# A change to a kernel

A Trainium2 kernel in Tile for eight cores. Each change is traced through the code before it is run; then its result is given, and at the end why.

## The inputs

From the reference program:

~~~python
D_MODEL = 1024
BATCH = 1
SEQ = 1024
DEPTH = 2
FOX_HEADS = 8
FOX_HEAD_DIM = 64
FOX_WIDTH = FOX_HEADS * FOX_HEAD_DIM
RET_HEADS = 4
RET_HEAD_DIM = 128
RET_WIDTH = RET_HEADS * RET_HEAD_DIM
MIX_WIDTH = FOX_WIDTH + RET_WIDTH
IN_COLS = 3 * FOX_WIDTH + FOX_HEADS + 4 * RET_WIDTH
D_FF = 4 * D_MODEL
Q_BLOCK = 128
RET_CHUNK = 128
ROPE_BASE = 10000.0
LN_EPS = 1e-5
GN_EPS = 1e-5
DEEPNORM_ALPHA = (2 * DEPTH) ** 0.25
DEEPNORM_BETA = (8 * DEPTH) ** -0.25
kernel_name = "fox_retention_hybrid_deepnorm"
SPLITS = [FOX_WIDTH, 2 * FOX_WIDTH, 3 * FOX_WIDTH, 3 * FOX_WIDTH + FOX_HEADS,
          3 * FOX_WIDTH + FOX_HEADS + RET_WIDTH, 3 * FOX_WIDTH + FOX_HEADS + 2 * RET_WIDTH,
          3 * FOX_WIDTH + FOX_HEADS + 3 * RET_WIDTH]
_drawn_inputs = setup_float32
def setup_float32(seed: int = 0) -> dict:
    key = jax.random.key(0)
    ks = jax.random.split(key, 12)
    f32 = jnp.float32
    x = jax.random.normal(ks[0], (BATCH, SEQ, D_MODEL), f32)
    w_in = jax.random.normal(ks[1], (DEPTH, D_MODEL, IN_COLS), f32) * D_MODEL ** -0.5
    col = jnp.arange(IN_COLS)
    is_value = (((col >= SPLITS[1]) & (col < SPLITS[2]))
                | ((col >= SPLITS[5]) & (col < SPLITS[6])))
    w_in = w_in * jnp.where(is_value, DEEPNORM_BETA, 1.0).astype(f32)
    w_out = jax.random.normal(ks[2], (DEPTH, MIX_WIDTH, D_MODEL), f32) * (MIX_WIDTH ** -0.5 * DEEPNORM_BETA)
    w_ff1 = jax.random.normal(ks[3], (DEPTH, D_MODEL, D_FF), f32) * (D_MODEL ** -0.5 * DEEPNORM_BETA)
    w_ff2 = jax.random.normal(ks[4], (DEPTH, D_FF, D_MODEL), f32) * (D_FF ** -0.5 * DEEPNORM_BETA)
    ln1_g = 1.0 + 0.02 * jax.random.normal(ks[5], (DEPTH, D_MODEL), f32)
    ln1_b = 0.02 * jax.random.normal(ks[6], (DEPTH, D_MODEL), f32)
    ln2_g = 1.0 + 0.02 * jax.random.normal(ks[7], (DEPTH, D_MODEL), f32)
    ln2_b = 0.02 * jax.random.normal(ks[8], (DEPTH, D_MODEL), f32)
    b_forget = jax.random.uniform(ks[9], (DEPTH, FOX_HEADS), f32, 1.0, 5.0)
    ret_gn_g = 1.0 + 0.02 * jax.random.normal(ks[10], (DEPTH, RET_HEADS, RET_HEAD_DIM), f32)
    return {"x": x, "w_in": w_in, "w_out": w_out, "w_ff1": w_ff1, "w_ff2": w_ff2,
            "ln1_g": ln1_g, "ln1_b": ln1_b, "ln2_g": ln2_g, "ln2_b": ln2_b,
            "b_forget": b_forget, "ret_gn_g": ret_gn_g}
def setup_float32(seed=0):
    import zlib
    import numpy as np
    out = dict(_drawn_inputs(seed))
    spreads = {}
    factors = {'ret_gn_g': 8.0}
    for name, (base, spread) in spreads.items():
        noise = np.random.default_rng([zlib.crc32(name.encode()), seed]).standard_normal(out[name].shape)
        drawn = base * np.exp(spread * noise) if base else spread * noise
        out[name] = __import__('jax').numpy.asarray(drawn.astype(out[name].dtype))
    for name, factor in factors.items():
        out[name] = (out[name] * factor).astype(out[name].dtype)
    return out
def setup_inputs():
    return {k: jnp.asarray(v).astype(jnp.bfloat16) for k, v in setup_float32(0).items()}
~~~

## The kernel

This version passes the check below.

~~~python
import ml_dtypes
import numpy as np
import concourse.bass as bass
from concourse import mybir
from concourse.libnrt import PhysicalAddress
from concourse.replica_groups import get_dma_mask_from_physical, logical_to_physical_core_id
BF = mybir.dt.bfloat16
F32 = mybir.dt.float32
ALU = mybir.AluOpType
ACT = mybir.ActivationFunctionType
AX = mybir.AxisListType
G = [list(range(8))]
ALPHA = 4.0 ** 0.25
EPS = 1e-5
CORD = (0, 2, 1, 3)
KORD = (0, 1, 4, 5, 2, 3, 6, 7)
CORES = ("core_a", "core_b", "hbm")
def input_shard_spec():
    return {"x": (None, CORES, None)}
def _tables():
    inv = 10000.0 ** (-np.arange(64, dtype=np.float64) / 64)
    t = np.arange(1024, dtype=np.float64)
    ang = t[:, None] * inv[None, :]
    rope = np.concatenate([np.cos(ang), np.cos(ang), -np.sin(ang), np.sin(ang)], 1)
    lg = np.log(1.0 - 2.0 ** (-5.0 - np.arange(4)))[None, :]
    dec = np.concatenate([np.exp(lg * t[:, None]), np.exp(-lg * t[:, None]) * 128.0 ** -0.5], 1)
    return rope.reshape(8, 128, 256).astype(ml_dtypes.bfloat16), dec.reshape(8, 128, 8).astype(np.float32)
def kernel(tc, ins, outs):
    nc = tc.nc
    out = outs[0]
    bf = ml_dtypes.bfloat16
    i128 = np.arange(128)
    rope_t, dec_t = _tables()
    tab_d = nc.inline_tensor(rope_t, name="rope_tab")
    dec_d = nc.inline_tensor(dec_t, name="decay_tab")
    sq = np.zeros((4, 128, 128), np.float32)
    sq[0] = np.eye(128)
    sq[3] = ALPHA * np.eye(128)
    sq[1] = np.where(i128[None, :] > i128[:, None], -1e30, 0.0)
    sq[2] = (i128[:, None] <= i128[None, :]).astype(np.float32)
    sq_d = nc.inline_tensor(sq.astype(bf), name="sq_tab")
    tri_d = nc.inline_tensor(
        np.stack([sq[2], np.ones((128, 128), np.float32)]), name="tri_tab")
    from contextlib import ExitStack
    with ExitStack() as es:
        cst = es.enter_context(tc.tile_pool(name="cst", bufs=1))
        wp = es.enter_context(tc.tile_pool(name="wp", bufs=1))
        ffp = es.enter_context(tc.tile_pool(name="ffp", bufs=9))
        act = es.enter_context(tc.tile_pool(name="act", bufs=1))
        wk = es.enter_context(tc.tile_pool(name="wk", bufs=2))
        sm = es.enter_context(tc.tile_pool(name="sm", bufs=4))
        ps = es.enter_context(tc.tile_pool(name="ps", bufs=4, space=bass.MemoryType.PSUM))
        big = es.enter_context(tc.tile_pool(name="big", bufs=2, space=bass.MemoryType.PSUM))
        es.enter_context(tc.manual_schedule(engines={mybir.EngineType.PE, mybir.EngineType.SP, mybir.EngineType.Activation, mybir.EngineType.DVE}))
        x_nat = act.tile([128, 1024], BF, name="Sm")
        nc.sync.dma_start(out=x_nat[:], in_=ins["x"][0])
        pid = nc.sync.partition_id()
        def mm(o, a, b, start, stop):
            nc.tensor.matmul(o, a, b, start=start, stop=stop, skip_group_check=True)
        DEP = mybir.DependencyInfo(mybir.DependencyClass.Sync, mybir.DependencyReason.DATA)
        def after(inst, prior):
            tc.add_manual_dep(inst.ins, prior.ins.name, DEP, reason="stream order")
        stream = []
        depth = [4]
        def wdma(out, in_, first=None):
            i = nc.sync.dma_start(out=out, in_=in_)
            if first is not None:
                after(i, first)
            if len(stream) >= 18:
                after(i, stream[-depth[0]])
            stream.append(i)
            return i
        identt = cst.tile([128, 128], BF, name="identt")
        ident = identt[:]
        nc.scalar.dma_start(out=ident, in_=sq_d[0])
        nc.scalar.preload_act_table_set("natural_log_exp_and_others")
        wz = cst.tile([128, 512], BF, name="wz")
        nc.vector.memset(wz[:], 0.0)
        def load_vf(l):
            w = ins["w_in"]
            wvf = wp.tile([128, 8, 129], BF, name="wvf")
            def cols(start, n):
                return w[l, :, bass.ds(start, n)].rearrange("(k p) n -> p k n", p=128)
            wdma(wvf[:, :, 0:64], cols(pid * 64 + 1024, 64))
            wdma(wvf[:, :, 65:129], cols(pid * 64 + 2568, 64))
            wdma(wvf[:, :, 64:65], cols(pid + 1536, 1))
            return wvf
        def load_qk(l, first=None):
            w = ins["w_in"]
            wqk = wp.tile([128, 8, 128], BF, name="wqk")
            def part(a, b):
                for i in range(2):
                    wdma(wqk[:, a:b, i * 64:i * 64 + 64],
                         w[l, a * 128:b * 128, bass.ds(pid * 64 + 512 * i, 64)].rearrange("(k p) n -> p k n", p=128), xevs[0] if xevs and l == 0 else None)
            part(0, 2 if l == 0 else 8)
            return wqk, part
        def load_rqk(l, between=lambda k: None):
            w = ins["w_in"]
            wrqk = [wp.tile([128, 1024], BF, name=f"wrqk{k}") for k in range(8)]
            for k in range(8):
                wdma(wrqk[k][:], w[l, k * 128:(k + 1) * 128, 1544:2568])
                between(k)
            return wrqk
        def load_rg(l):
            wrg = wp.tile([128, 8, 512], BF, name="wrg")
            for c in range(4):
                wdma(wrg[:, c * 2:c * 2 + 2, :], ins["w_in"][l, c * 256:(c + 1) * 256, 3080:3592].rearrange("(k p) n -> p k n", p=128))
            return wrg
        def lnload(i):
            nme = ("ln1_g", "ln1_b", "ln2_g", "ln2_b")[i]
            nc.sync.dma_start(out=lnrow[i * 16:(i + 1) * 16, :], in_=ins[nme][:, :].rearrange("l (k p) -> (l k) p", p=128))
        def load_out(l):
            gn = wp.tile([128, 512], BF, name="gn")
            wdma(gn[:], ins["ret_gn_g"][l].rearrange("h d -> (h d)").unsqueeze(0).to_broadcast([128, 512]))
            wo = [wp.tile([128, 1024], BF, name=f"wo{k}") for k in range(8)]
            for k in range(8 if l else 5):
                wdma(wo[k][:], ins["w_out"][l, k * 128:(k + 1) * 128, :])
                if l == 0 and k < 4:
                    lnload(k)
            return wo, gn
        def load_w1(l, c, first=None):
            t = ffp.tile([128, 8, 512], BF, name="wff")
            for h in range(4):
                wdma(t[:, 2 * h:2 * h + 2, :], ins["w_ff1"][l, h * 256:(h + 1) * 256, c * 512:(c + 1) * 512].rearrange("(k p) n -> p k n", p=128),
                     first if h == 0 else None)
            return t
        def load_w2(l, c):
            t = ffp.tile([128, 4, 1024], BF, name="wff")
            for h in range(4):
                r = c * 512 + h * 128
                wdma(t[:, h, :], ins["w_ff2"][l, r:r + 128, :])
            return t
        qa = cst.tile([128, 1024], BF, name="qa")
        ka = cst.tile([128, 1024], BF, name="ka")
        epst = cst.tile([128, 1], F32, name="epst")
        nc.gpsimd.memset(epst[:], EPS)
        nc.vector.memset(qa[64:128, :], 0.0)
        nc.vector.memset(qa[64:67, :], 1.0)
        nc.vector.memset(ka[64:128, :], 0.0)
        nc.vector.memset(ka[96:97, :], 1.0)
        tab = cst.tile([128, 256], BF, name="tab")
        dec = cst.tile([128, 8], F32, name="dec")
        rtab = cst.tile([128, 2, 8, 128], BF, name="rtab")
        lfp = [cst.tile([128, 16], F32, name=f"lfp{i}") for i in range(4)]
        for t in lfp:
            nc.gpsimd.memset(t[:], 0.0)
        xevs = []
        wvf = load_vf(0)
        wqk, qk_part = load_qk(0)
        bfg = cst.tile([128, 2], BF, name="bfg")
        for l in range(2):
            wdma(bfg[:, l:l + 1], ins["b_forget"][l:l + 1, bass.ds(pid, 1)].to_broadcast([128, 1]))
        nc.sync.dma_start(out=dec[:], in_=dec_d[bass.ds(pid, 1)].rearrange("a p f -> p (a f)"))
        def warm(n):
            t = big.tile([128, 1024], F32, name="big")
            for _ in range(n):
                mm(t[:, 0:512], wz[:, 0:128], wz[:], True, True)
        warm(5)
        xT = [wk.tile([128, 2, 128], BF, name=f"xT{c}") for c in range(4)]
        for c in range(4):
            tp = ps.tile([128, 2, 128], BF, name="ps")
            for j in range(2):
                nc.tensor.transpose(tp[:, j, :], x_nat[:, (c * 2 + j) * 128:(c * 2 + j + 1) * 128], ident)
            xev = (nc.vector.tensor_copy if c % 2 == 0 else nc.scalar.copy)(xT[c][:], tp[:])
        warm(9)
        cs = cst.tile([128, 3, 128], BF, name="cs")
        maskneg, mask01, identa = (cs[:, i, :] for i in range(3))
        tri = cst.tile([128, 2, 128], F32, name="tri")
        lnrow = cst.tile([64, 128], BF, name="lnrow")
        xevs.append(xev)
        qk_part(2, 4)
        qk_part(4, 8)
        nc.sync.dma_start(out=tab[:], in_=tab_d[bass.ds(pid, 1)].rearrange("a p f -> p (a f)"))
        def small(k):
            if k == 0:
                nc.sync.dma_start(out=tri[:], in_=tri_d[:].rearrange("a p f -> p a f"))
            elif k == 3:
                wdma(cs[:], sq_d[1:4].rearrange("a p f -> p a f"))
        wrqk = load_rqk(0, small)
        wrg = load_rg(0)
        wo, gn = load_out(0)
        half = pid % 2
        w1h, w2h = [], []
        def load_w1h(c, first=None, split=4):
            t = ffp.tile([128, 8, 512], BF, name="wff")
            def part(a, b, first):
                for h in range(a, b):
                    wdma(t[:, 2 * h:2 * h + 2, :], ins["w_ff1"][0, h * 256:(h + 1) * 256, bass.ds(half * 2048 + c * 512, 512)].rearrange("(k p) n -> p k n", p=128),
                         first if h == a else None)
            part(0, split, first)
            w1h.append(t)
            return lambda first: part(split, 4, first)
        def load_w2h(c):
            t = ffp.tile([128, 4, 1024], BF, name="wff")
            for h in range(4):
                wdma(t[:, h, :], ins["w_ff2"][0, bass.ds(half * 2048 + c * 512 + h * 128, 128), :])
            w2h.append(t)
        w1, w2 = [], []
        lnp = cst.tile([128, 64], F32, name="lnp")
        class Rows:
            def __init__(self, rest=True):
                h = big.tile([128, 1024], F32, name="big")
                self.parts = [h[:, 0:512]]
                if rest:
                    self.add_rest()
            def add_rest(self):
                self.parts += [ps.tile([128, n], F32, name="ps")[:] for n in (384, 128)]
            def cols(self, a, n):
                if a < 512:
                    return self.parts[0][:, a:a + n]
                if a < 896:
                    return self.parts[1][:, a - 512:a - 512 + n]
                return self.parts[2][:, a - 896:a - 896 + n]
        def ln_moments(y, todo):
            st = new_stats()
            for i in todo:
                nc.vector.bn_stats(st[:, i, :], y.parts[i])
            mv = sm.tile([128, 2], F32, name="lnmv")
            nc.vector.bn_aggr(mv[:], st[:].rearrange("p a b -> p (a b)"))
            return mv
        def ln_rstd(mv):
            rstd = sm.tile([128, 1], F32, name="lnr")
            nc.scalar.activation(rstd[:], mv[:, 1:2], ACT.Ln, bias=epst[:])
            nc.scalar.activation(rstd[:], rstd[:], ACT.Exp, scale=-0.5)
            return rstd
        def new_stats():
            return sm.tile([128, 3, 6], F32, name="lnst")
        def ln_T(y, gi, bi):
            mv = ln_moments(y, (0, 1, 2))
            negm = sm.tile([128, 1], F32, name="lnn")
            nc.vector.tensor_scalar(negm[:], mv[:, 0:1], -1.0, None, ALU.mult)
            xc = [wk.tile([128, 256], BF, name=f"xh{c}") for c in range(4)]
            nc.vector.tensor_scalar(xc[0][:], y.cols(0, 256), negm[:], None, ALU.add)
            rstd = ln_rstd(mv)
            diag = wk.tile([128, 128], BF, name="diag")
            nc.vector.tensor_scalar(diag[:], ident, rstd[:], None, ALU.mult)
            nc.vector.tensor_scalar(xc[1][:], y.cols(256, 256), negm[:], None, ALU.add)
            for c, a, n in ((2, 0, 256), (3, 0, 128), (3, 128, 128)):
                nc.scalar.activation(xc[c][:, a:a + n], y.cols(c * 256 + a, n), ACT.Identity, bias=negm[:])
            warm(6)
            xo = [wk.tile([128, 2, 128], BF, name=f"xT{c}") for c in range(4)]
            for c in CORD:
                tp = ps.tile([128, 2, 128], F32, name="ps")
                for j in range(2):
                    mm(tp[:, j, :], xc[c][:, j * 128:(j + 1) * 128], diag[:], j == 0, j == 1)
                for j in range(2):
                    k = c * 2 + j
                    if c >= 2:
                        nc.scalar.activation(xo[c][:, j, :], tp[:, j, :], ACT.Identity,
                                             bias=lnp[:, bi + k:bi + k + 1], scale=lnp[:, gi + k:gi + k + 1])
                    else:
                        nc.vector.tensor_scalar(xo[c][:, j, :], tp[:, j, :], lnp[:, gi + k:gi + k + 1],
                                                lnp[:, bi + k:bi + k + 1], ALU.mult, ALU.add)
            return xo
        def residual(y, xt, ks=range(8)):
            for k in ks:
                mm(y.cols(k * 128, 128), xt[k // 2][:, k % 2, :], identa, k in (0, 4, 7), False)
        for l in range(2):
            xg = [act.tile([128, 8, 2, 128], BF, name=f"xg{c}") for c in range(4)]
            rcv = act.tile([128, 8, 384], BF, name="rcv")
            rrecv = act.tile([128, 8, 64], BF, name="rrecv")
            frecv = act.tile([128, 8, 64], BF, name="frecv")
            ccs = ExitStack()
            cc = ccs.enter_context(tc.collective(
                replica_groups=G, alternate_barrier_sems=True, shared_outs=[t[:] for t in (*xg, rcv, rrecv, frecv)], sems=7))
            def a2a(n, dst, src):
                inc = cc.remote_dma_broadcast_einops(dst[:], src[:], remote_sem=cc.sems[n], rearrange="R p S f -> S p R f")
                cc.wait_inc(cc.sems[n], inc, acquire=[dst[:]])
            for c in CORD if l else range(4):
                inc = cc.remote_dma_broadcast_einops(
                    xg[c][:], xT[c][:], remote_sem=cc.sems[c], repeat="R p k f -> S p R k f")
                cc.wait_inc(cc.sems[c], inc, acquire=[xg[c][:]])
            if l == 1:
                depth[0] = 3
                w1 += [load_w1(1, c, cc.triggers[-1]) for c in range(8)]
                w2 += [load_w2(1, 0)]
                depth[0] = 4
            rs = [act.tile([128, 512], BF, name=f"rs{h}") for h in range(2)]
            rot = act.tile([128, 4, 128], BF, name="rot0")
            snd = act.tile([128, 8, 384], BF, name="snd")
            s4 = snd[:].rearrange("p (h two) c -> p h two c", two=2)
            rp = []
            def rqk(ks):
                if not rp:
                    if l == 0:
                        rp.extend(ps.tile([128, 512], F32, name="ps")[:] for _ in range(2))
                    else:
                        rpt = big.tile([128, 1024], F32, name="big")
                        rp.extend(rpt[:, h * 512:(h + 1) * 512] for h in range(2))
                for k in ks:
                    for h in range(2):
                        mm(rp[h], xT[k // 2][:, k % 2, :], wrqk[k][:, h * 512:(h + 1) * 512], k == 0, k == 7)
            def rope_evac():
                for h in (1, 0):
                    nc.scalar.copy(rs[h][:], rp[h])
            v3 = lambda t: t.rearrange("p (g d) -> p g d", d=128)
            rt = [act.tile([128, 512], BF, name=f"rt{i}") for i in range(4)]
            def rope_sin(h, e):
                sin, sv, tv = rtab[:, 1, 4 * h:4 * h + 4, :], v3(rs[h][:]), v3(rt[2 * h + 1][:])
                e.tensor_tensor(tv[:, :, 0:64], sv[:, :, 64:128], sin[:, :, 0:64], ALU.mult)
                e.tensor_tensor(tv[:, :, 64:128], sv[:, :, 0:64], sin[:, :, 64:128], ALU.mult)
            def rope_cos(h, e):
                e.tensor_tensor(v3(rt[2 * h][:]), v3(rs[h][:]), rtab[:, 0, 4 * h:4 * h + 4, :], ALU.mult)
            def rope_add(h):
                nc.vector.tensor_tensor(rot[:] if h == 0 else s4[:, :, 0, 256:384], v3(rt[2 * h][:]), v3(rt[2 * h + 1][:]), ALU.add)
            def rope_T():
                rtp = ps.tile([128, 4, 2, 128], BF, name="ps")
                for h in range(2):
                    for g in range(4):
                        nc.tensor.transpose(rtp[:, g, h, :], rot[:, g, :] if h == 0 else s4[:, g, 0, 256:384], ident)
                return rtp
            def rope_send(rtp):
                nc.vector.tensor_copy(s4[:, :, 0, 0:256], rtp[:].rearrange("p g h d -> p g (h d)"))
                nc.vector.tensor_copy(s4[:, :, 1, :], s4[:, :, 0, :])
                a2a(4, rcv, snd)
            rgt = []
            box = {}
            def rg_part(ks):
                if not rgt:
                    rgt.append(ps.tile([128, 512], F32, name="ps"))
                rg = rgt[0]
                for k in ks:
                    mm(rg[:], xT[k // 2][:, k % 2, :], wrg[:, k, :], k == 0, k == 7)
            def rg_evac():
                rgr = act.tile([128, 512], BF, name="rs0")
                nc.scalar.copy(rgr[:], rgt[0][:])
                rgt.append(rgr)
            def gating(step):
                if step == 0:
                    box["rgs"] = act.tile([128, 512], BF, name="rs1")
                    box["rgg"] = act.tile([128, 512], BF, name="rt0")
                    nc.vector.tensor_scalar(box["rgs"][:], rgt[1][:], -80.0, None, ALU.max)
                    nc.vector.tensor_tensor(box["rgg"][:], box["rgs"][:], gn[:], ALU.mult)
                    box["ge"] = act.tile([128, 512], F32, name="ge")
                    box["sg"] = act.tile([128, 512], BF, name="sg")
                elif step == 1:
                    nc.scalar.activation(box["ge"][:], box["rgs"][:], ACT.Exp, scale=-1.0)
                elif step == 2:
                    nc.scalar.activation(box["ge"][:], box["ge"][:], ACT.Ln, bias=1.0)
                elif step == 3:
                    nc.scalar.activation(box["sg"][:], box["ge"][:], ACT.Exp, scale=-1.0)
                else:
                    gate = wk.tile([128, 512], BF, name="gate")
                    (nc.gpsimd if l else nc.vector).tensor_tensor(gate[:], box["sg"][:], box["rgg"][:], ALU.mult)
                    rgt.append(gate)
            if l == 1:
                rqk(range(8))
                rope_evac()
                for h in range(2):
                    rope_sin(h, nc.vector)
                    rope_cos(h, nc.vector)
                    rope_add(h)
            vfA = big.tile([128, 2, 512], F32, name="big")
            vfB = big.tile([128, 2, 512], F32, name="big")[:, 0, :] if l == 0 else ps.tile([128, 512], F32, name="ps")[:]
            qkh = [ps.tile([128, 512], F32, name="ps") for _ in range(2)]
            def qk_k(k):
                for hf in range(2):
                    mm(qkh[hf][:], wqk[:, k, :], xg[k // 2][:, hf * 4:hf * 4 + 4, k % 2, :], k == 0, k == 7)
            for k in KORD if l else range(8):
                for t in range(8):
                    vt = vfA[:, t // 3, :] if t < 6 else vfB
                    mm(vt[:, t % 3 * 129:(t % 3 + 1) * 129], xg[k // 2][:, t, k % 2, :], wvf[:, k, :],
                       k == 0 and t % 3 == 0, k == 7)
                if l == 0 and k == 1:
                    qk_k(k - 1)
                    qk_k(k)
            if l == 1:
                rope_send(rope_T())
            z = sm.tile([128, 8], F32, name="z")
            va = vfA[:, :, 0:387].rearrange("p b (j c) -> p b j c", c=129)
            vb = vfB[:, 0:258].rearrange("p (j c) -> p j c", c=129)
            nc.vector.tensor_scalar(z[:, 0:6].rearrange("p (b j) -> p b j", j=3), va[:, :, :, 64], bfg[:, l:l + 1], None, ALU.add)
            nc.vector.tensor_scalar(z[:, 6:8], vb[:, :, 64], bfg[:, l:l + 1], None, ALU.add)
            za = sm.tile([128, 8], F32, name="za")
            nc.vector.scalar_tensor_tensor(za[:], z[:], -1.0, z[:], ALU.mult, ALU.min)
            nc.scalar.activation(za[:], za[:], ACT.Exp)
            nc.scalar.activation(za[:], za[:], ACT.Ln, bias=1.0)
            V = act.tile([128, 8, 129], BF, name="V")
            nc.scalar.copy(V[:, 0:6, :].rearrange("p (b j) c -> p b j c", j=3), va)
            nc.vector.tensor_copy(V[:, 6:8, :], vb)
            nc.vector.memset(V[:, 6:8, 64:65], 1.0)
            lf = lfp[0][:, 8:16]
            nc.vector.scalar_tensor_tensor(lf, z[:], 0.0, za[:], ALU.min, ALU.subtract)
            for n, (a, b) in enumerate(((1, 2), (0, 2), (0, 4))):
                nc.vector.tensor_tensor(lfp[n + 1][:, 8:16], lfp[n][:, 8 - a:16 - a], lfp[n][:, 8 - b:16 - b], ALU.add)
            nc.vector.memset(V[:, 0:6, 64:65], 1.0)
            if l == 0:
                for i in range(1):
                    nc.vector.tensor_tensor(rtab[:, i, :, :], tab[:, i * 128:(i + 1) * 128].unsqueeze(1).to_broadcast([128, 8, 128]),
                                            dec[:].unsqueeze(2).to_broadcast([128, 8, 128]), ALU.mult)
            for k in KORD[:6] if l == 1 else (2, 3, 4, 5):
                qk_k(k)
            cpt = big.tile([128, 1024], F32, name="big")
            cps = cpt[:, 0:8]
            mm(cps, tri[:, 0, :], lf, True, False)
            mm(cps, tri[:, 1, :], lfp[3][:, 8:16], False, True)
            if l == 0:
                for k in (6, 7):
                    qk_k(k)
                rqk(range(2))
            cn = sm.tile([128, 8], F32, name="cn")
            csp = sm.tile([128, 8, 3], BF, name="csp")
            nc.vector.tensor_scalar(csp[:, :, 0], cps, -1.0, None, ALU.mult)
            nc.vector.scalar_tensor_tensor(cn[:], cps, -1.0, csp[:, :, 0], ALU.mult, ALU.subtract)
            nc.vector.tensor_copy(csp[:, :, 1], cn[:])
            nc.vector.tensor_tensor(csp[:, :, 2], cn[:], csp[:, :, 1], ALU.subtract)
            if l == 1:
                for k in KORD[6:]:
                    qk_k(k)
            nc.vector.tensor_copy(ka[0:64, 512:1024], qkh[1][64:128, :])
            nc.vector.tensor_scalar(qa[0:64, 512:1024], qkh[1][0:64, :], 0.125, None, ALU.mult)
            nc.scalar.copy(ka[0:64, 0:512], qkh[0][64:128, :])
            nc.scalar.activation(qa[0:64, 0:512], qkh[0][0:64, :], ACT.Copy, scale=0.125)
            cr = [big.tile([128, 1024], F32, name="big")[:, 0:512], ps.tile([128, 512], F32, name="ps")[:]]
            for j in range(8):
                mm(cr[j // 4][0:3, j % 4 * 128:j % 4 * 128 + 128], csp[:, j, :], ident, True, True)
            nc.scalar.copy(ka[64:67, 0:512], cr[0][0:3, :])
            nc.vector.tensor_copy(ka[64:67, 512:1024], cr[1][0:3, :])
            if l == 0:
                for i in range(1, 2):
                    nc.vector.tensor_tensor(rtab[:, i, :, :], tab[:, i * 128:(i + 1) * 128].unsqueeze(1).to_broadcast([128, 8, 128]),
                                            dec[:].unsqueeze(2).to_broadcast([128, 8, 128]), ALU.mult)
            if l == 0:
                rqk(range(2, 4))
            else:
                rg_part(range(5))
            Sm = act.tile([128, 8, 128], BF, name="Sm")
            ips = []
            def ret_inner(hf):
                ip = ps.tile([128, 4, 128], F32, name="ps")
                for j in range(4):
                    n = hf * 4 + j
                    mm(ip[:, j, :], rcv[:, n, 128:256], rcv[:, n, 0:128], True, True)
                ips.append(ip)
            def ret_mask(hf):
                nc.vector.tensor_tensor(Sm[:, hf * 4:hf * 4 + 4, :], ips[hf][:], mask01.unsqueeze(1).to_broadcast([128, 4, 128]), ALU.mult)
            def state_sums(ns):
                if "stp" not in box:
                    box["stp"] = ps.tile([128, 7, 64], F32, name="ps")
                stp = box["stp"]
                for n in ns:
                    for m in range(n + 1):
                        mm(stp[:, n, :], rcv[:, m, 256:384], V[:, m, 65:129], m == 0, m == n)
            def ret_states(ns=range(7)):
                state_sums(ns)
                stp = box["stp"]
                st = act.tile([128, 7, 64], BF, name="st")
                nc.scalar.copy(st[:], stp[:])
                return st
            def ret_out(st):
                ro = ps.tile([128, 8, 64], F32, name="ps")
                for n in range(8):
                    mm(ro[:, n, :], Sm[:, n, :], V[:, n, 65:129], True, n == 0)
                    if n:
                        mm(ro[:, n, :], rcv[:, n, 0:128], st[:, n - 1, :], False, True)
                return ro
            def ret_send(ro, copy):
                rsend = act.tile([128, 8, 64], BF, name="rsend")
                copy(rsend[:], ro[:])
                a2a(5, rrecv, rsend)
            rv = rrecv[:].rearrange("p (h a) b -> p h (a b)", a=2)
            def ret_bn(hs):
                if "gst" not in box:
                    box["gst"] = sm.tile([128, 4, 6], F32, name="gst")
                for h in hs:
                    nc.vector.bn_stats(box["gst"][:, h, :], rv[:, h, :])
            def ret_stats(hs=range(4)):
                ret_bn(hs)
                gst = box["gst"]
                gmv = sm.tile([128, 4, 2], F32, name="gmv")
                for h in (3, 0, 1, 2):
                    nc.vector.bn_aggr(gmv[:, h, :], gst[:, h, :])
                return gmv
            def ret_rstd(gmv):
                grs = sm.tile([128, 4], F32, name="grs")
                nc.scalar.activation(grs[:], gmv[:, :, 1], ACT.Ln, bias=epst[:])
                nc.scalar.activation(grs[:], grs[:], ACT.Exp, scale=-0.5)
                return grs
            rn = [wk.tile([128, 128], BF, name=f"rn{h}") for h in range(4)]
            def ret_centre(gmv, hs):
                for h in hs:
                    nc.vector.scalar_tensor_tensor(rn[h][:], rv[:, h, :], gmv[:, h, 0:1], rgt[2][:, h * 128:(h + 1) * 128], ALU.subtract, ALU.mult)
            def ret_scale(grs):
                for h in range(4):
                    if l == 1 and h == 3:
                        nc.gpsimd.tensor_tensor(rn[h][:], rn[h][:], grs[:, h:h + 1].to_broadcast([128, 128]), ALU.mult)
                    elif h % 2 or (l == 1 and h == 2):
                        nc.scalar.activation(rn[h][:], rn[h][:], ACT.Copy, scale=grs[:, h:h + 1])
                    else:
                        nc.vector.tensor_scalar(rn[h][:], rn[h][:], grs[:, h:h + 1], None, ALU.mult)
                return [t[:] for t in rn]
            fsend = act.tile([128, 8, 64], BF, name="fsend")
            Ss, PTs = {}, {}
            def f_scores(i, S, o, last=True):
                n = (i + 1) * 128
                for b0 in range(0, n, 512):
                    b1 = min(n, b0 + 512)
                    mm(S[:, o + b0:o + b1], qa[0:96, i * 128:(i + 1) * 128], ka[0:96, b0:b1], True, b1 < n)
                mm(S[:, o + n - 128:o + n], ident, maskneg, False, True)
            def f_max(i, S, o):
                nm = sm.tile([128, 1], BF, name=f"nm{i % 4}")
                nc.vector.tensor_reduce(nm[:], S[:, o:o + (i + 1) * 128], AX.X, ALU.max, negate=True)
                Ss[i] = (S, nm)
            def f_big(i):
                Ss[i] = big.tile([128, 1024], F32, name="big")
                f_scores(i, Ss[i], 0)
            def f_row(i):
                S, nm = Ss[i]
                mm(S[0:1, 0:128], nm[:], ident, True, True)
                (nc.scalar.copy if i == 7 else nc.vector.tensor_copy)(qa[96:97, i * 128:(i + 1) * 128], S[0:1, 0:128])
            def f_probs(pairs):
                T = ps.tile([128, 4, 128], F32, name="ps")
                PT = wk.tile([128, 4, 128], BF, name=f"PT{len(PTs) % 8 // 4}{len(PTs) % 2}")
                for n, (i, j) in enumerate(pairs):
                    mm(T[:, n, :], ka[:, j * 128:(j + 1) * 128], qa[:, i * 128:(i + 1) * 128], n == 0, j < i)
                    if j == i:
                        mm(T[:, n, :], maskneg, ident, False, True)
                    PTs[i, j] = PT[:, n, :]
                return nc.scalar.activation(PT[:, 0:len(pairs), :], T[:, 0:len(pairs), :], ACT.Exp)
            def f_pv(f, i):
                for j in range(i + 1):
                    mm(f[:, i % 4, :], PTs[i, j], V[:, j, 0:65], j == 0, j == i)
            def f_norm(f, h):
                rinv = sm.tile([128, 4], F32, name="rinv")
                nc.vector.reciprocal(rinv[:], f[:, :, 64])
                nc.vector.tensor_tensor(fsend[:, h:h + 4, :], f[:, :, 0:64], rinv[:].unsqueeze(2).to_broadcast([128, 4, 64]), ALU.mult)
            f_big(7)
            f_max(7, Ss[7], 0)
            if l == 0:
                rqk(range(4, 8))
                rope_evac()
                rope_sin(1, nc.gpsimd)
                rope_cos(1, nc.gpsimd)
                f_big(6)
                f_max(6, Ss[6], 0)
                rg_part(range(1))
                f_row(7)
                rg_part(range(1, 3))
            else:
                ret_inner(0)
                f_big(6)
                ret_mask(0)
                f_max(6, Ss[6], 0)
                rg_part(range(5, 8))
                f_row(7)
                rg_evac()
                state_sums(range(5))
            for i in (7, 6, 5, 4):
                f_probs([(i, j) for j in range(4)])
                if i == 6 and l == 0:
                    rtp = rope_T()
                lastp = f_probs([(i, j) for j in range(4, i + 1)])
                if i == 6:
                    foh = ps.tile([128, 4, 65], F32, name="ps")
                if i < 7:
                    f_pv(foh, i + 1)
                if i == 6 and l == 0:
                    rg_part(range(4, 8))
                    rope_send(rtp)
                    for k in range(5, 8):
                        wdma(wo[k][:], ins["w_out"][0, k * 128:(k + 1) * 128, :], cc.triggers[-1])
                    w1h_rest = load_w1h(0, None, 3)
                if i == 7 and l == 0:
                    rope_sin(0, nc.vector)
                    rope_cos(0, nc.vector)
                if i > 4:
                    f_row(i - 1)
                if i > 5:
                    f_big(i - 2)
                elif i == 5:
                    SA = big.tile([128, 1024], F32, name="big")
                    f_scores(3, SA, 0)
                    f_scores(2, SA, 512)
                if i == 7 and l == 0:
                    rope_add(0)
                    rope_add(1)
                    rg_part(range(3, 4))
                if i == 6 and l == 0:
                    rg_evac()
                if i > 5:
                    f_max(i - 2, Ss[i - 2], 0)
                elif i == 5:
                    f_max(3, SA, 0)
                    f_max(2, SA, 512)
                if l == 1:
                    if i == 7:
                        gating(0)
                        ret_inner(1)
                        ret_mask(1)
                        box["st"] = ret_states(range(5, 7))
                        gating(1)
                    elif i == 6:
                        ret_send(ret_out(box["st"]), nc.vector.tensor_copy)
                        gating(2)
                    elif i == 5:
                        gating(3)
                        gating(4)
                elif i < 7:
                    gating(6 - i)
            SB = big.tile([128, 1024], F32, name="big")
            for b, o in ((1, 0), (0, 256)):
                f_scores(b, SB, o)
            if l == 0:
                ret_inner(0)
            def row(t, b, o):
                mm(t[0:1, o:o + 128], Ss[b][1][:], ident, True, True)
            if l == 1:
                row(SB, 3, 768)
                nc.scalar.copy(qa[96:97, 384:512], SB[0:1, 768:896])
                f_max(1, SB, 0)
                f_max(0, SB, 256)
                f_pv(foh, 4)
                row(SA, 2, 0)
                nc.scalar.copy(qa[96:97, 256:384], SA[0:1, 0:128])
                ret_bn((3, 0, 1))
                f_probs([(3, j) for j in range(4)])
                for b in (1, 0):
                    row(SB, b, 512 + b * 128)
                nc.vector.tensor_copy(qa[96:97, 0:256], SB[0:1, 512:768])
                f_probs([(2, j) for j in range(3)])
                gmv = ret_stats((2,))
                nc.gpsimd.tensor_tensor(rn[3][:], rv[:, 3, :], gmv[:, 3, 0:1].to_broadcast([128, 128]), ALU.subtract)
                nc.gpsimd.tensor_tensor(rn[3][:], rn[3][:], rgt[2][:, 384:512], ALU.mult)
                ret_centre(gmv, range(3))
            else:
                for b in (3, 2):
                    row(SA, b, b * 128 - 256)
                nc.vector.tensor_copy(qa[96:97, 256:512], SA[0:1, 0:256])
                ret_mask(0)
                f_max(1, SB, 0)
                f_max(0, SB, 256)
                box["st"] = ret_states()
                ret_inner(1)
                ret_mask(1)
                f_pv(foh, 4)
                f_probs([(3, j) for j in range(4)])
                for b in (1, 0):
                    row(SB, b, 512 + b * 128)
                nc.vector.tensor_copy(qa[96:97, 0:256], SB[0:1, 512:768])
                f_probs([(2, j) for j in range(3)])
            f_probs([(1, 0), (1, 1), (0, 0)])
            if l == 0:
                f_norm(foh, 4)
                ro = ret_out(box["st"])
                ret_send(ro, nc.scalar.copy)
            if l == 0:
                gating(3)
            else:
                rsrc = ret_scale(ret_rstd(gmv))
                f_norm(foh, 4)
            fol = ps.tile([128, 4, 65], F32, name="ps")
            for i in (3, 2, 1, 0):
                f_pv(fol, i)
            f_norm(fol, 0)
            if l == 0:
                tpl = ps.tile([128, 64], BF, name="ps")
                nc.tensor.transpose(tpl[:], lnrow[:], ident[0:64, 0:64])
                nc.vector.tensor_copy(lnp[:], tpl[:])
            a2a(6, frecv, fsend)
            if l == 0:
                gating(4)
            if l == 0:
                w1h_rest(cc.triggers[-1])
                load_w1h(1)
                load_w1h(2)
                load_w1h(3)
                for c in range(4):
                    load_w2h(c)
            ccs.close()
            if l == 0:
                xp = [act.tile([128, 2, 128], BF, name=f"xg{c}") for c in range(4)]
                prt = act.tile([128, 1024], BF, name="Sm")
                c2 = ExitStack()
                cc2 = c2.enter_context(tc.collective(
                    replica_groups=G, alternate_barrier_sems=True, shared_outs=[t[:] for t in (*xp, prt)], sems=6))
            else:
                fg = [act.tile([128, 8, 256], BF, name=f"xg{c}") for c in range(4)]
                for t in fg:
                    nc.gpsimd.memset(t[:], 0.0)
                c2 = ExitStack()
                cc2 = c2.enter_context(tc.collective(replica_groups=G, alternate_barrier_sems=True, shared_outs=[t[:] for t in fg], sems=4))
            yh = Rows(l == 0)
            residual(yh, xT, range(8 if l == 0 else 4))
            warm(4 if l == 0 else 1)
            groups = ((0, 512), (512, 384), (896, 128))
            def out_T(part, src, copies):
                mts = []
                for g in range(2):
                    tp = ps.tile([128, 2, 128], BF, name="ps")
                    for j in range(2):
                        nc.tensor.transpose(tp[:, j, :], src[g * 2 + j], ident)
                    mt = act.tile([128, 2, 128], BF, name=f"mT{part}{g}")
                    copies[g](mt[:], tp[:])
                    mts.append(mt)
                return mts
            def out_mm(part, mts, gs, last):
                for a, n in gs:
                    for j in range(4):
                        mm(yh.cols(a, n), mts[j // 2][:, j % 2, :], wo[part * 4 + j][:, a:a + n],
                           False, last and j == 3)
            fsrc = [frecv[:, 2 * j:2 * j + 2, :].rearrange("p a b -> p (a b)") for j in range(4)]
            copies = (nc.scalar.copy, nc.scalar.copy if l == 0 else nc.vector.tensor_copy)
            if l == 0:
                gmv = ret_stats()
                p0, p1 = 0, 1
                m0 = out_T(0, fsrc, copies)
                grs = ret_rstd(gmv)
                ret_centre(gmv, range(4))
                rsrc = ret_scale(grs)
            else:
                p0, p1 = 1, 0
                m0 = out_T(1, rsrc, copies)
                yh.add_rest()
            out_mm(p0, m0, groups[:1], False)
            if l == 1:
                residual(yh, xT, range(4, 8))
            out_mm(p0, m0, groups[1:2], False)
            m1 = out_T(p1, rsrc if l == 0 else fsrc, (nc.vector.tensor_copy, nc.scalar.copy))
            out_mm(p0, m0, groups[2:], False)
            out_mm(p1, m1, groups, True)
            x1T = ln_T(yh, l * 8, 16 + l * 8)
            if l == 0:
                def to_partner(sends):
                    for arm in tc.SwitchCoreId([mybir.EngineType.Pool], n=128):
                        me = arm.logical % 8
                        phys = [logical_to_physical_core_id(arm.logical - me + r, 0) for r in range(8)]
                        other = PhysicalAddress.from_phys(phys[me ^ 1], node_id=arm.node_id_4)
                        for sem, dst, src in sends:
                            cc2.remote_dma(dst, src, remote_sem=cc2.sems[sem], pid=other.pnc, routing_id=other.rid,
                                           dma_engine_mask=get_dma_mask_from_physical(phys[me], phys[me ^ 1]))
                        for sem, dst, src in sends:
                            cc2.wait_inc(cc2.sems[sem], get_dma_mask_from_physical(phys[me ^ 1], phys[me]).bit_count(), acquire=[dst])
                to_partner([(c, xp[c][:], x1T[c][:]) for c in CORD])
                wrqk = load_rqk(1)
                wvf = load_vf(1)
                wqk, _ = load_qk(1)
                wrg = load_rg(1)
                wo, gn = load_out(1)
            else:
                w2 += [load_w2(l, c) for c in range(1, 8)]
            def up(w, xt, dst, first):
                if first:
                    hp = big.tile([128, 1024], F32, name="big")[:, 0:512].rearrange("p (a b) -> p a b", b=128)
                else:
                    hp = ps.tile([128, 4, 128], F32, name="ps")
                pairs = [(j, k) for k in KORD for j in range(4)] if first else \
                    [(j, k) for j in range(4) for k in range(8)]
                for n, (j, k) in enumerate(pairs):
                    mm(hp[:, j, :], w[:, k, j * 128:(j + 1) * 128], xt[k // 2][:, k % 2, :], n == 0, n == 31)
                hr = wk.tile([128, 4, 128], BF, name="hr")
                nc.scalar.activation(hr[:], hp, ACT.Relu) if first else nc.scalar.activation(hr[:], hp[:], ACT.Relu)
                nc.vector.tensor_tensor(dst, hr[:], hr[:], ALU.mult)
            hT = [act.tile([128, 16, 128], BF, name=n) for n in ("snd", "rcv")]
            parts = ((0, 512), (512, 384), (896, 128))
            if l == 0:
                for t, xt in enumerate((x1T, xp)):
                    for c in range(4):
                        up(w1h[c], xt, hT[t][:, c * 4:c * 4 + 4, :], t == 0 and c == 0)
                psd = act.tile([128, 1032], BF, name="V")
                for hf in range(2):
                    dp = ps.tile([128, 512], F32, name="ps")
                    for c in range(4):
                        for kk in range(4):
                            mm(dp[:], hT[1][:, c * 4 + kk, :], w2h[c][:, kk, hf * 512:(hf + 1) * 512], c + kk == 0, c + kk == 6)
                    (nc.vector.tensor_copy if hf else nc.scalar.copy)(psd[:, hf * 512:(hf + 1) * 512], dp[:])
                to_partner([(4 + hf, prt[:, hf * 512:(hf + 1) * 512], psd[:, hf * 512:(hf + 1) * 512]) for hf in range(2)])
                y2 = Rows()
                residual(y2, x1T)
                order = [(c, kk, p) for c in range(2) for kk in range(4) for p in parts]
                last = [(c, kk, p) for p in parts for c in (2, 3) for kk in range(4)]
                for n, (c, kk, (a, m)) in enumerate(order + last):
                    if n == len(order):
                        for b, w in parts:
                            mm(y2.cols(b, w), ident, prt[:, b:b + w], False, False)
                    mm(y2.cols(a, m), hT[0][:, c * 4 + kk, :], w2h[c][:, kk, a:a + m], False, c == 3 and kk == 3)
                c2.close()
                xT = ln_T(y2, 32, 48)
                continue
            for c in range(8):
                up(w1[c], x1T, hT[c // 4][:, c % 4 * 4:c % 4 * 4 + 4, :], c == 0)
            y2 = Rows()
            residual(y2, x1T)
            order = [(c, kk, p) for c in range(6) for kk in range(4) for p in parts]
            order += [(c, kk, p) for p in parts for c in (6, 7) for kk in range(4)]
            for c, kk, (a, n) in order:
                mm(y2.cols(a, n), hT[c // 4][:, c % 4 * 4 + kk, :], w2[c][:, kk, a:a + n],
                   False, c == 7 and kk == 3)
            gb = [act.tile([128, 1024], BF, name="Sm"), act.tile([128, 1032], BF, name="V")[:, 0:1024]]
            for i, nme in enumerate(("ln2_g", "ln2_b")):
                nc.scalar.dma_start(out=gb[i][:, :], in_=ins[nme][1:2, :].to_broadcast([128, 1024]))
            fin = [act.tile([128, 256], BF, name=f"rt{c}") for c in range(4)]
            xh = [act.tile([128, 256], F32, name=n) for n in ("fx0", "fx1", "fx2", "ge")]
            cols = [slice(c * 256, (c + 1) * 256) for c in range(4)]
            mv = ln_moments(y2, (0, 1, 2))
            nc.vector.scalar_tensor_tensor(xh[0][:], y2.cols(0, 256), mv[:, 0:1], gb[0][:, cols[0]], ALU.subtract, ALU.mult)
            rstd = ln_rstd(mv)
            nmr = sm.tile([128, 1], F32, name="lnn")
            nc.vector.scalar_tensor_tensor(nmr[:], mv[:, 0:1], -1.0, rstd[:], ALU.mult, ALU.mult)
            for c in range(2):
                if c:
                    nc.vector.scalar_tensor_tensor(xh[c][:], y2.cols(c * 256, 256), mv[:, 0:1], gb[0][:, cols[c]], ALU.subtract, ALU.mult)
                nc.vector.scalar_tensor_tensor(fin[c][:], xh[c][:], rstd[:], gb[1][:, cols[c]], ALU.mult, ALU.add)
            for c in range(2, 4):
                for a, n in ((0, 256),) if c == 2 else ((0, 128), (128, 128)):
                    nc.scalar.activation(xh[c][:, a:a + n], y2.cols(c * 256 + a, n), ACT.Identity, bias=nmr[:], scale=rstd[:])
                nc.vector.tensor_tensor(xh[c][:], xh[c][:], gb[0][:, cols[c]], ALU.mult)
                nc.vector.tensor_tensor(fin[c][:], xh[c][:], gb[1][:, cols[c]], ALU.add)
            for arm in tc.SwitchCoreId([mybir.EngineType.Pool], n=128):
                me = arm.logical % 8
                phys = [logical_to_physical_core_id(arm.logical - me + r, 0) for r in range(8)]
                if me:
                    root = PhysicalAddress.from_phys(phys[0], node_id=arm.node_id_4)
                    for c in range(4):
                        cc2.remote_dma(fg[c][:, me, :], fin[c][:], remote_sem=cc2.sems[c], pid=root.pnc,
                                       routing_id=root.rid, dma_engine_mask=get_dma_mask_from_physical(phys[me], phys[0]))
                else:
                    cc2.wait_entry_barrier(synchronizes=[t[:] for t in fg])
                    total = sum(get_dma_mask_from_physical(p, phys[0]).bit_count() for p in phys[1:])
                    for c in range(4):
                        cc2.wait_inc(cc2.sems[c], total, acquire=[fg[c][:]])
            c2.close()
            for c in range(4):
                nc.scalar.dma_start(out=out[0, 0:128, cols[c]], in_=fin[c][:])
            for c in range(4):
                nc.sync.dma_start(out=out[0].rearrange("(r p) f -> p r f", p=128)[:, 1:8, cols[c]], in_=fg[c][:, 1:8, :])
~~~

## The check

Each version is built for the chip and then run in the instruction-level simulator with its race detector on. The run must end, and the outputs must be finite and agree with the reference within bounds. A version can fail by a data race, a semaphore race, a deadlock, NaN or inf, wrong values, a read of memory that it has not written, or a refusal by the build. The simulator fills memory that was never written with NaN and refuses most reads of bytes that still belong to an earlier tile. Tile gives a tile its slot at its first write; tiles of one tag take their slots in the order in which the code first writes them, while other ready work may be reordered; a deadlock over slots is found when the kernel is built.

## Change 1, to the kernel above

~~~diff
--- before.py
+++ after.py
@@ -473,6 +473,9 @@
                 return gmv
             def ret_rstd(gmv):
                 grs = sm.tile([128, 4], F32, name="grs")
+                if l == 1:
+                    nc.gpsimd.tensor_scalar(grs[:], gmv[:, :, 1], EPS, -0.5, ALU.add, ALU.pow)
+                    return grs
                 nc.scalar.activation(grs[:], gmv[:, :, 1], ACT.Ln, bias=epst[:])
                 nc.scalar.activation(grs[:], grs[:], ACT.Exp, scale=-0.5)
                 return grs
@@ -619,6 +622,7 @@
                 nc.vector.tensor_copy(qa[96:97, 0:256], SB[0:1, 512:768])
                 f_probs([(2, j) for j in range(3)])
                 gmv = ret_stats((2,))
+                grs = ret_rstd(gmv)
                 nc.gpsimd.tensor_tensor(rn[3][:], rv[:, 3, :], gmv[:, 3, 0:1].to_broadcast([128, 128]), ALU.subtract)
                 nc.gpsimd.tensor_tensor(rn[3][:], rn[3][:], rgt[2][:, 384:512], ALU.mult)
                 ret_centre(gmv, range(3))
@@ -646,7 +650,7 @@
             if l == 0:
                 gating(3)
             else:
-                rsrc = ret_scale(ret_rstd(gmv))
+                rsrc = ret_scale(grs)
                 f_norm(foh, 4)
             fol = ps.tile([128, 4, 65], F32, name="ps")
             for i in (3, 2, 1, 0):
~~~

### Trace

1. Hunks.
 - Hunk 1: in `ret_rstd`, the `l == 1` branch replaces two ScalarE activations with one GpSimd `tensor_scalar`. It reads `gmv[:, :, 1]` ([128,4], F32, element step 2) and writes `grs` ([128,4], F32, pool `sm`, bufs=4).
 - Hunk 2: `grs = ret_rstd(gmv)` is called directly after `gmv = ret_stats((2,))`, ahead of the two Pool operations on `rn[3]`.
 - Hunk 3: `ret_scale(ret_rstd(gmv))` becomes `ret_scale(grs)`.
 No PSUM bank, collective semaphore or DRAM region is touched.

2. Names. Is `grs` bound at hunk 3 when `l == 1`? Hunk 2 stands in the `if l == 1:` arm that starts with `row(SB, 3, 768)`, and hunk 3 stands in the `else` of `if l == 0`. Both run in the second trip, in that order. In the first trip `grs = ret_rstd(gmv)` is reached later, after `m0 = out_T(0, fsrc, copies)`, with `l` = 0. The new branch is skipped there, and the Ln and Exp lines still run with `epst`. The `grs` inside `ret_rstd` is a local of that function.

3. Who writes the input? `ret_bn((3, 0, 1))` fills three slices of `gst`, and `ret_stats((2,))` fills slice 2. The loop `for h in (3, 0, 1, 2)` then runs `bn_aggr` into `gmv[:, h, :]` for all four heads. Column 1 is the variance, so the new instruction reads elements 1, 3, 5 and 7 of each partition, all written by DVE earlier in the code. Tile tracks that read after write and emits the DVE-to-Pool semaphore wait. The read cannot meet unwritten bytes.

4. Operand legality. Input and output are both in SBUF: `sm` has no PSUM space argument. The rule that GpSimd cannot touch PSUM (the Trainium skill, "PSUM — Partial Sum Buffer") is therefore not met. Both are F32 at 4-byte offsets, with the partition taken from dim 0 with count 128. The shapes agree: `gmv[:, :, 1]` is [128,4], as is `grs[:]`. The scalars `EPS` and `-0.5` are immediates. Is `pow` legal as the second operation on this engine? The Trainium skill does not say, and no printed line uses it on any engine. This stays the open risk.

5. Values. The old form is exp(-0.5·ln(v + 1e-5)); the new one is (v + 1e-5)^(-0.5), with `op0` = add and `op1` = pow in that order. For v = 0 the result is 1e-5^(-0.5), about 316, which is finite. For v = 1 it is about 0.999995. A variance is not negative, so the base is at least about 1e-5 and the power does not give NaN. The result is at least as exact as the table path, since the Trainium skill, "ScalarE: Activation LUTs", gives exp an error budget of 400 ULP.

6. Readers of `grs`. In `ret_scale` with `l` = 1: h=0 runs on DVE with `grs[:, 0:1]`; h=1 and h=2 run on ScalarE with `scale=grs[:, h:h + 1]`; h=3 runs on Pool with a broadcast. The DVE and ScalarE readers get cross-engine waits on the Pool write from Tile. Could the Pool reader see stale bytes from the Pool writer? Consecutive Pool instructions are no barrier between Q7 cores, but each core serves its own 16 partitions, and writer and reader both use partition p for lane p. No core reads what another core wrote, and Tile tracks the dependency anyway.

7. Could the new Pool operation close a cycle? Pool is missing from the `manual_schedule` engine set, so its work may be reordered by readiness. The operation needs only `gmv`, which depends on `rrecv` arriving through sem 5, sent at i = 6. The next Pool work, on `rn[3]`, needs that same `gmv`. The last exchange, `a2a(6, frecv, fsend)`, comes later in the code and waits on nothing that the new operation withholds. `ret_scale` feeds `out_T(1, rsrc, copies)`, still later. All edges point forward.

8. Slots. The tag `grs` gets one tile per layer, against four slots: two tiles in all, so neither waits for a release. The first write moves earlier within layer 1 but stays the second write of its tag. `gmv` likewise has two tiles in four slots.

9. Removed ScalarE work. Ln and Exp in layer 1 had only `grs` as output. No semaphore is incremented by hand there, and `epst` is still read in `ln_rstd`. With those two gone, ScalarE goes from the `f_probs` activations to the h=1 and h=2 scales. Their Copy, like the later Exp and Ln, gets its table handled as before: a compiler pass puts in the loads.

10. Weighing. Names, shapes, values, ordering, slots and queues all close. The riskiest access is the read of `grs` by three engines; it is closed by the single tracked write in `ret_rstd`, ahead of `ret_scale(grs)`. What remains is whether the builder takes `ALU.pow` on GpSimd; no printed line speaks against it, and a refusal would come before everything else. The forecast is a pass, with a build refusal as the next likeliest outcome.

Verdict before the run: it passes the check (chance of passing: 82 in 100).

### Result

The version was refused by the build.

~~~text
AssertionError: tensor_scalar on nc.gpsimd: op0=add and op1=pow must each be one of bypass, add, subtract, mult, max, min, is_equal, is_gt, is_ge, is_le, is_lt, the Pool engine's TENSOR_SCALAR op set (neuron-cc: NCC_IXCG966 "Instruction engine check failed (Pool)"; a bit-vector op pair is a Vector-engine-only form there, NCC_IBIR766). not_equal and the bit-vector ops run on nc.vector.tensor_scalar; divide, pow, mod and abs_max on neither engine's tensor_scalar
~~~

## Why change 1 failed

Another version passed the same check. Against the failing version:

~~~diff
--- before.py
+++ after.py
@@ -134,6 +134,8 @@
         ka = cst.tile([128, 1024], BF, name="ka")
         epst = cst.tile([128, 1], F32, name="epst")
         nc.gpsimd.memset(epst[:], EPS)
+        mhalf = cst.tile([128, 1], F32, name="mhalf")
+        nc.gpsimd.memset(mhalf[:], -0.5)
         nc.vector.memset(qa[64:128, :], 0.0)
         nc.vector.memset(qa[64:67, :], 1.0)
         nc.vector.memset(ka[64:128, :], 0.0)
@@ -474,7 +476,8 @@
             def ret_rstd(gmv):
                 grs = sm.tile([128, 4], F32, name="grs")
                 if l == 1:
-                    nc.gpsimd.tensor_scalar(grs[:], gmv[:, :, 1], EPS, -0.5, ALU.add, ALU.pow)
+                    nc.gpsimd.tensor_tensor(grs[:], gmv[:, :, 1], epst[:].to_broadcast([128, 4]), ALU.add)
+                    nc.gpsimd.tensor_tensor(grs[:], grs[:], mhalf[:].to_broadcast([128, 4]), ALU.pow)
                     return grs
                 nc.scalar.activation(grs[:], gmv[:, :, 1], ACT.Ln, bias=epst[:])
                 nc.scalar.activation(grs[:], grs[:], ACT.Exp, scale=-0.5)
~~~

The added line `nc.gpsimd.tensor_scalar(grs[:], gmv[:, :, 1], EPS, -0.5, ALU.add, ALU.pow)` asks the Pool engine for a two-operation `tensor_scalar` whose second operation is `pow`. The deciding rule comes from the message: each of `op0` and `op1` must belong to the Pool engine's TENSOR_SCALAR set, which is bypass, add, subtract, mult, max, min and five comparisons. `ALU.add` is in it and `ALU.pow` is not. The message adds that `pow` is on neither engine's `tensor_scalar`, so moving the line to `nc.vector` would not have helped. The assertion is raised while the instruction is being built, when the second trip, `l == 1`, reaches the call of `ret_rstd`.

The repair (hunk 2) splits the work into two `nc.gpsimd.tensor_tensor` instructions, one with `ALU.add` and one with `ALU.pow`. Hunk 1 supplies the second operand, a [128,1] tile `mhalf` set to -0.5 and broadcast to four columns; `epst` already existed. No `tensor_scalar` with `pow` remains, and the version passed, so the builder takes `pow` in this other form. This cures the fault: the same (variance + `EPS`) to the power -0.5 is still computed.

On a chip. The build refuses this version, so no program exists and nothing reaches a chip.

The trace in hindsight. Step 4 asked the right question, "Is `pow` legal as the second operation on this engine?", and then left it open. Step 10 turned the gap into support for a pass: "no printed line speaks against it". That was absence of a rule used as evidence.

The printed code gave grounds for doubt. Every `tensor_scalar` in the passing kernel uses `ALU.mult`, `ALU.add` or `ALU.max`, all on `nc.vector`. The only arithmetic printed for Pool is `tensor_tensor`, with `ALU.mult` or `ALU.subtract`; its other compute lines are `memset`. Each inverse square root goes through an Ln and an Exp activation. The change therefore brought in both a new instruction form for Pool and a new operation. The set itself is stated only in the message, which anyone knowing the checker's rules could apply to the printed line.

Two other steps claim more than the code shows, though the refusal did not turn on them. Step 5 calls the new form at least as exact as the table path, but nothing printed gives the accuracy of `pow`. Step 7 says that `a2a(6, frecv, fsend)` waits on nothing that the new operation withholds. In the second trip `f_norm(foh, 4)`, which writes half of `fsend`, stands on DVE behind the h=0 scale in `ret_scale(grs)`, and that scale waits for `grs`. DVE is in the `manual_schedule` set, so in code order the exchange does wait for the new operation. The wait still points forward and closes no cycle.

To carry over. When a change moves arithmetic to another engine, check each operation against the set allowed for that exact instruction on that engine: here `pow` was refused in `tensor_scalar` on `nc.gpsimd`, while the version using it in `tensor_tensor` passed.
